# Two-layer transformer trunk with dilated and latent attention and an MLP

A Trainium2 kernel in Tile, and a series of changes to it. Each change is traced through the code, then its result is given.

The kernel keeps the activations feature-major in eight resident `xT` tiles and runs two layers over them: a modulated norm, four pairs of dilated heads, four pairs of latent heads, the output projection and an MLP in groups of hidden blocks. Each matmul weight is loaded by `SY` into `raw`, rounded by `A` into `wh` and its remainder formed by `G` into `wl`, so that `mm3` rebuilds a nearly fp32 product from three float32r matmuls in PSUM. In layer 0 `make_bias` writes the distance bias of every dilated head to the DRAM tile `bias_d`, and `head` loads it block by block in both layers. Buffers come from tags with a fixed number of slots; a tile takes its slot at its first write and gives it up after its last access. The scheduler derives the waits for data from the recorded reads and writes, so slot counts and code order help decide whether the kernel can be built.

## The inputs

The reference program's inputs, by name, type and shape:

~~~text
x: float32 [1, 512, 1024]
c: float32 [1, 1024]
positions: int32 [1, 512]
w_mod: float32 [2, 1024, 6144]
b_mod: float32 [2, 6144]
g_norm_mix: float32 [2, 1024]
w_in: float32 [2, 1024, 1952]
g_q_dil: float32 [2, 64]
g_k_dil: float32 [2, 64]
g_cq: float32 [2, 256]
w_q_up: float32 [2, 256, 768]
g_ckv: float32 [2, 128]
w_kv_up: float32 [2, 128, 1024]
g_q_nope: float32 [2, 64]
g_q_rope: float32 [2, 32]
g_k_nope: float32 [2, 64]
g_k_rope: float32 [2, 32]
w_out: float32 [2, 1024, 1024]
g_norm_mlp: float32 [2, 1024]
w_mlp_in: float32 [2, 1024, 4096]
w_mlp_out: float32 [2, 4096, 1024]
~~~

## The kernel

This version passes the check below.

~~~python
import math
from contextlib import ExitStack
import numpy as np
import concourse.bass as bass
import concourse.tile as tile
from concourse import mybir
from concourse._compat import with_exitstack
F32 = mybir.dt.float32
F32R = mybir.dt.float32r
I32 = mybir.dt.int32
AF = mybir.ActivationFunctionType
OP = mybir.AluOpType
AX = mybir.AxisListType
L = 2
D = 1024
S = 512
H = 8
EPS = 1e-6
NQ, NR = 64, 32
W_C = 416
CFGS = ((128, 1), (512, 4), (2048, 16))
SLOPES = [2.0 ** (-8.0 * (h + 1) / H) for h in range(H)]
C_BMOD, C_GMIX, C_GMLP, C_GQD, C_GKD, C_GCQ, C_GCKV, C_GQN, C_GKN, N_COL = 0, 48, 56, 64, 65, 66, 68, 69, 70, 71
@with_exitstack
def trunk(ctx: ExitStack, tc: tile.TileContext, a):
    nc = tc.nc
    V, A, G, T, SY = nc.vector, nc.scalar, nc.gpsimd, nc.tensor, nc.sync
    const = ctx.enter_context(tc.tile_pool(name="const", bufs=1))
    pool = ctx.enter_context(tc.tile_pool(name="pool", bufs=1))
    psum = ctx.enter_context(tc.tile_pool(name="psum", bufs=1, space=bass.MemoryType.PSUM))
    dram = ctx.enter_context(tc.tile_pool(name="dram", bufs=1, space=bass.MemoryType.DRAM))
    uid = [0]
    def nm(p):
        uid[0] += 1
        return f"{p}{uid[0]}"
    BUFS = dict(h=8, qk=8, ot=8, pt=4, zz=3, raw=2, wh=4, wl=4, P=3, b=2, s=2, o=1, st=12, mm=4, sc=2, tr=2)
    def t4(tag, shape, dt=F32R):
        return pool.tile(list(shape), dt, tag=tag, bufs=BUFS[tag], name=nm(tag))
    def s2(shape=(128, 512), dt=F32, tag="s"):
        return pool.tile(list(shape), dt, tag=tag, bufs=BUFS[tag], name=nm(tag))
    def small(n, name="t"):
        return pool.tile([128, n], F32, tag="st", bufs=BUFS["st"], name=nm(name))
    def ps(tag, shape=(128, 512)):
        return psum.tile(list(shape), F32, tag=tag, bufs=BUFS[tag], name=nm(tag))
    def f(ap):
        return ap.bitcast(F32)
    def rot(i):
        return const.tile([128, 4, 2, 16], F32, tag=f"rot{i}", name=nm("rot"))
    def col(n, name):
        return const.tile([128, n], F32, name=nm(name))
    posc = const.tile([128, 4], I32, name="posc")
    SY.dma_start(posc, a["pos"].rearrange("(t p) -> p t", p=128))
    cs = col(8, "cs")
    SY.dma_start(cs, a["c"].rearrange("(p k) -> p k", k=8))
    inv = col(16, "inv")
    SY.dma_start(inv, bass.AP(tensor=a["inv"].tensor, offset=a["inv"].offset, ap=[[0, 128], [1, 16]]))
    pf = col(4, "pf")
    V.tensor_copy(pf, posc)
    ang = const.tile([128, 4, 16], F32, name="ang")
    for t in range(4):
        V.tensor_scalar(ang[:, t], inv, pf[:, t:t + 1], None, op0=OP.mult)
    kf = const.tile([128, 4, 16], F32, name="kf")
    V.tensor_scalar(kf, ang, 1.0 / (2 * math.pi), 12582912.0, op0=OP.mult, op1=OP.add)
    V.tensor_scalar(kf, kf, 12582912.0, None, op0=OP.subtract)
    c1 = 6.28125
    c2 = float(np.float32(np.round((2 * math.pi - c1) * 2.0 ** 20) / 2.0 ** 20))
    c3 = 2 * math.pi - c1 - c2
    for cc in (c1, c2, c3):
        V.scalar_tensor_tensor(ang, kf, -cc, ang, op0=OP.mult, op1=OP.add)
    PI_ = 3.1415925
    V.tensor_scalar(ang, ang, PI_, -PI_, op0=OP.min, op1=OP.max)
    V.scalar_tensor_tensor(kf, ang, -1.0, ang, op0=OP.mult, op1=OP.max)
    V.tensor_scalar(kf, kf, -1.0, math.pi / 2, op0=OP.mult, op1=OP.add)
    sin = const.tile([128, 4, 16], F32, name="sin")
    cos = const.tile([128, 4, 16], F32, name="cos")
    A.activation(sin, ang, AF.Sin)
    A.activation(cos, kf, AF.Sin)
    pre = A.preload_act_table_set("natural_log_exp_and_others")
    tc.keep_in_program_order(pre)
    ctx.enter_context(tc.issue_after(pre.ins))
    e = small(8)
    A.activation(e, cs, AF.Exp, scale=-1.0)
    V.tensor_scalar(e, e, 1.0, None, op0=OP.add)
    V.reciprocal(e, e)
    V.tensor_tensor(cs, cs, e, op=OP.mult)
    csd = dram.tile([128, 8], F32, name="csd")
    SY.dma_start(csd, cs)
    cb = const.tile([128, D], F32, name="cb")
    csr = csd.rearrange("p k -> (p k)")
    SY.dma_start(cb, bass.AP(tensor=csr.tensor, offset=csr.offset, ap=[[0, 128], [1, D]]))
    modc = [col(48, f"mod{l}") for l in range(L)]
    cols = [col(N_COL, f"cols{l}") for l in range(L)]
    for l in range(L):
        SY.dma_start(cols[l], a["cols"][l])
    def mod_block(l, i, early=False):
        w = t4(("qk", "ot")[i % 2] if early else "zz", [128, D], F32)
        SY.dma_start(w, a["wmod"][l, i])
        V.scalar_tensor_tensor(w, w, 1.0, cb, op0=OP.mult, op1=OP.mult, accum_out=modc[l][:, i:i + 1])
    def mod_done(l, i0, i1):
        V.tensor_tensor(modc[l][:, i0:i1], modc[l][:, i0:i1], cols[l][:, C_BMOD + i0:C_BMOD + i1], op=OP.add)
    amix = [col(8, f"am{l}") for l in range(L)]
    amlp = [col(8, f"al{l}") for l in range(L)]
    def mod_norm(l, second, early=False):
        b0 = 24 * second
        for i in range(16):
            mod_block(l, b0 + i, early)
        mod_done(l, b0, b0 + 16)
        dst = (amlp if second else amix)[l]
        g0 = C_GMLP if second else C_GMIX
        V.scalar_tensor_tensor(dst, modc[l][:, b0 + 8:b0 + 16], 1.0, cols[l][:, g0:g0 + 8],
                               op0=OP.add, op1=OP.mult)
    def mod_gate(l, second):
        b0 = 24 * second + 16
        for i in range(8):
            mod_block(l, b0 + i)
        mod_done(l, b0, b0 + 8)
    xT = [const.tile([128, S], F32, name=f"x{j}") for j in range(8)]
    for j in range(8):
        SY.dma_start(xT[j], a["xT"][j])
    ident = const.tile([128, 128], F32, name="ident")
    ones = const.tile([128, 128], F32, name="ones")
    SY.dma_start(ident, a["ident"])
    V.memset(ones, 1.0)
    mod_norm(0, 0, True)
    def rsqrt_tiny(v, n):
        y, t = small(n), small(n)
        A.activation(t, v, AF.Ln)
        A.activation(y, t, AF.Exp, scale=-0.5)
        V.tensor_tensor(t, v, y, op=OP.mult)
        V.scalar_tensor_tensor(t, t, -0.5, y, op0=OP.mult, op1=OP.mult)
        V.scalar_tensor_tensor(y, t, 1.5, y, op0=OP.add, op1=OP.mult)
        return y
    def load_split(src, n, shape=None, hi_eng=None, lo_eng=None):
        raw = pool.tile([128, 1024], F32, tag="raw", bufs=BUFS["raw"], name=nm("raw"))[:, :n]
        hi = pool.tile([128, 1024], F32R, tag="wh", bufs=BUFS["wh"], name=nm("wh"))[:, :n]
        lo = pool.tile([128, 1024], F32R, tag="wl", bufs=BUFS["wl"], name=nm("wl"))[:, :n]
        SY.dma_start(raw, src)
        A.activation(hi, raw, AF.Copy)
        (lo_eng or G).tensor_tensor(lo, raw, f(hi), op=OP.subtract)
        return hi, lo
    def mm3(out, sh, sl, mh, ml, first, last):
        T.matmul(out, sh, mh, start=first, stop=False)
        T.matmul(out, sl, mh, start=False, stop=False)
        T.matmul(out, sh, ml, start=False, stop=last)
    HALF = [slice(0, 256), slice(256, 512)]
    def norm(hf, A_, b_, hh, hl):
        w1_, w2_ = s2([128, 2, 256], tag="P"), s2([128, 2, 256], tag="P")
        acc, v, y, t = w1_[:, 0], w1_[:, 1], w2_[:, 0], w2_[:, 1]
        for j in range(8):
            if j == 0:
                A.activation(acc, xT[j][:, hf], AF.Square)
            else:
                sq = s2([128, 256])
                A.activation(sq, xT[j][:, hf], AF.Square)
                V.tensor_tensor(acc, acc, sq, op=OP.add)
        p = ps("mm")[:, :256]
        T.matmul(p, ones, acc, start=True, stop=True)
        V.tensor_scalar(v, p, 1.0 / D, EPS, op0=OP.mult, op1=OP.add)
        A.activation(t, v, AF.Ln)
        A.activation(y, t, AF.Exp, scale=-0.5)
        V.tensor_tensor(t, v, y, op=OP.mult)
        V.scalar_tensor_tensor(t, t, -0.5, y, op0=OP.mult, op1=OP.mult)
        V.scalar_tensor_tensor(y, t, 1.5, y, op0=OP.add, op1=OP.mult)
        for j in range(8):
            u = s2([128, 256], tag="b")
            V.scalar_tensor_tensor(u, xT[j][:, hf], A_[:, j:j + 1], y, op0=OP.mult, op1=OP.mult)
            hi, lo = hh[j // 2][:, j % 2, hf], hl[j // 2][:, j % 2, hf]
            A.activation(hi, u, AF.Identity, bias=b_[:, j:j + 1])
            V.scalar_tensor_tensor(lo, u, b_[:, j:j + 1], f(hi), op0=OP.add, op1=OP.subtract)
    def new_h():
        hh, hl = [], []
        for i in range(4):
            hh.append(t4("h", [128, 2, S]))
            hl.append(t4("h", [128, 2, S]))
        return hh, hl
    bias_d = dram.tile([4, 8, 128, S], F32, name="bias")
    def make_bias():
        posr = t4("ot", [128, S], I32)
        SY.dma_start(posr, bass.AP(tensor=a["pos"].tensor, offset=a["pos"].offset, ap=[[0, 128], [1, S]]))
        hl16 = []
        for src, n in ((posr, S), (posc, 4)):
            it = t4("ot", [128, 2, n], I32)
            ft = t4("ot", [128, 2, n], F32)
            V.tensor_scalar(it[:, 0], src, 16, None, op0=OP.arith_shift_right)
            V.tensor_scalar(it[:, 1], src, 65535, None, op0=OP.bitwise_and)
            V.tensor_copy(ft, it)
            hl16.append((ft[:, 0], ft[:, 1]))
        (rh, rl), (ch, cl) = hl16
        for qb in range(4):
            ln = t4("ot", [128, S], F32)
            SY.dma_start(ln, a["lnc"][qb])
            d, d2 = t4("ot", [128, S], F32), t4("ot", [128, S], F32)
            V.tensor_scalar(d, rh, ch[:, qb:qb + 1], None, op0=OP.subtract)
            V.tensor_scalar(d2, rl, cl[:, qb:qb + 1], None, op0=OP.subtract)
            V.scalar_tensor_tensor(d, d, 65536.0, d2, op0=OP.mult, op1=OP.add)
            V.scalar_tensor_tensor(d, d, -1.0, d, op0=OP.mult, op1=OP.max)
            for h in range(8):
                b = s2()
                V.scalar_tensor_tensor(b, d, SLOPES[h], ln, op0=OP.mult, op1=OP.add)
                SY.dma_start(bias_d[qb, h], b)
    def head(h, hd, score, bias, vals, o):
        pt = [(t4("pt", [128, 4, 256]), t4("pt", [128, 4, 256])) for _ in range(2)]
        for qb in range(4):
            sc = ps("sc")
            score(hd, sc, qb)
            m, l_, r_ = small(1), small(1), small(1)
            P = s2(tag="P")
            if bias:
                b = s2(tag="b")
                SY.dma_start(b, bias_d[qb, h])
                V.tensor_tensor_reduce(P, sc, b, op0=OP.add, op1=OP.min, scale=1.0, scalar=3e38, accum_out=m)
                A.activation(P, P, AF.Exp, bias=m, scale=-1.0, accum_out=l_)
            else:
                V.tensor_reduce(m, sc, axis=AX.X, op=OP.max, negate=True)
                A.activation(P, sc, AF.Exp, bias=m, scale=1.0, accum_out=l_)
            V.reciprocal(r_, l_)
            G.tensor_scalar(P, P, r_, 0.0, op0=OP.mult, op1=OP.add)
            tr = ps("tr", (128, 4, 128))
            for kc in range(4):
                T.transpose(tr[:, kc], P[:, kc * 128:(kc + 1) * 128], ident)
            c0 = (qb % 2) * 128
            hi, lo = (t[:, :, c0:c0 + 128] for t in pt[qb // 2])
            A.activation(hi, tr, AF.Copy)
            V.tensor_tensor(lo, tr, f(hi), op=OP.subtract)
        po = ps("mm")
        for qh in range(2):
            for kc in range(4):
                for w in range(2):
                    T.matmul(po[:, HALF[qh]], vals(hd, kc), pt[qh][w][:, kc], start=(kc == 0 and w == 0), stop=(kc == 3 and w == 1))
        lo = s2()
        r = slice(64 * hd, 64 * hd + 64)
        A.activation(lo[0:64], po[64:128], AF.Copy)
        V.tensor_tensor(o[r], po[0:64], lo[0:64], op=OP.add)
    hh, hl = new_h()
    for hf in HALF:
        norm(hf, amix[0], modc[0][:, 0:8], hh, hl)
    for l in range(L):
        cl = cols[l]
        def hx(t, k, c0, c1):
            return t[k // 2][:, k % 2, c0:c1]
        OT = []
        sm = (NQ + NR) ** -0.5
        kcol, mcol = col(1, "kcol"), col(1, "mcol")
        V.tensor_tensor(kcol, cl[:, C_GQD:C_GQD + 1], cl[:, C_GKD:C_GKD + 1], op=OP.mult)
        V.tensor_scalar(kcol, kcol, -(64.0 ** -0.5), None, op0=OP.mult)
        V.memset(mcol, sm)
        V.tensor_tensor(mcol[:64], cl[:64, C_GQN:C_GQN + 1], cl[:64, C_GKN:C_GKN + 1], op=OP.mult)
        V.tensor_scalar(mcol[:64], mcol[:64], sm, None, op0=OP.mult)
        def group(src, n):
            ws = []
            for i in range(4):
                hi, lo = load_split(src[i], 2 * n)
                ws.append((hi.rearrange("p (k n) -> p k n", k=2), lo.rearrange("p (k n) -> p k n", k=2)))
            for half in range(2):
                banks = [ps("mm")[:, :n] for _ in range(2)]
                for k in range(8):
                    for t in range(2):
                        c0 = half * 256 + t * 128
                        mm3(banks[t], hx(hh, k, c0, c0 + 128), hx(hl, k, c0, c0 + 128),
                            ws[k // 2][0][:, k % 2], ws[k // 2][1][:, k % 2], k == 0, k == 7)
                yield half, banks
        def dil_prep(pr):
            QS, KH, KL = (t4("qk", [128, 2, S]) for _ in range(3))
            VD = t4("qk", [128, 4, 2, 2, 64])
            for half, banks in group(a["win"][l, pr], 384):
                v = small(8)
                for t in range(2):
                    sq = s2([128, 4, 64])
                    A.activation(sq.rearrange("p h d -> p (h d)"), banks[t][:, 0:256], AF.Square)
                    V.tensor_reduce(v[:, 4 * t:4 * t + 4], sq, axis=AX.X, op=OP.add)
                V.tensor_scalar(v, v, 1.0 / 64, EPS, op0=OP.mult, op1=OP.add)
                rs = rsqrt_tiny(v, 8)
                dq = t4("zz", [128, 2, 4, 2, 64], F32)
                for t in range(2):
                    V.tensor_tensor(dq[:, t], banks[t][:, 0:256].rearrange("p (h o d) -> p h o d", h=4, o=1).to_broadcast([128, 4, 2, 64]),
                                    rs[:, 4 * t:4 * t + 4].rearrange("p (h o d) -> p h o d", o=1, d=1).to_broadcast([128, 4, 2, 64]),
                                    op=OP.mult)
                    src = banks[t][:, 256:384].rearrange("p (h d) -> p h d", h=2)
                    vt = VD[:, 2 * half + t]
                    A.activation(vt[:, :, 0], src, AF.Copy)
                    V.tensor_tensor(vt[:, :, 1], src, f(vt[:, :, 0]), op=OP.subtract)
                for is_k in range(2):
                    tr = ps("tr", (128, 2, 2, 128))
                    for hd in range(2):
                        for t in range(2):
                            T.transpose(tr[:, hd, t], dq[:, t, 2 * is_k + hd].rearrange("p a b -> p (a b)"), ident)
                    src = tr.rearrange("p h t c -> p h (t c)")
                    if is_k:
                        kh, kl = KH[:, :, HALF[half]], KL[:, :, HALF[half]]
                        A.activation(kh, src, AF.Copy, scale=kcol)
                        V.scalar_tensor_tensor(kl, src, kcol, f(kh), op0=OP.mult, op1=OP.subtract)
                    else:
                        q = QS[:, :, HALF[half]]
                        A.activation(q, src, AF.Copy)
                        V.tensor_tensor(q[64:128], src[64:128], f(q[64:128]), op=OP.subtract)
            def score(hd, sc, qb):
                q = QS[:, hd, qb * 128:(qb + 1) * 128]
                T.matmul(sc, q, KH[:, hd], start=True, stop=False)
                T.matmul(sc, q, KL[:, hd], start=False, stop=True)
            return score, lambda hd, kc: VD[:, kc, hd].rearrange("p a b -> p (a b)")
        def rope_tables(src, is_k):
            g = col(NR, "gr")
            SY.dma_start(g, bass.AP(tensor=src.tensor, offset=src.offset, ap=[[0, 128], [1, NR]]))
            C = rot(2 * is_k)
            Sn = rot(2 * is_k + 1)
            ga = g[:, 0:16].rearrange("p (o d) -> p o d", o=1).to_broadcast([128, 4, 16])
            gb = g[:, 16:32].rearrange("p (o d) -> p o d", o=1).to_broadcast([128, 4, 16])
            V.tensor_tensor(C[:, :, 0], cos, ga, op=OP.mult)
            V.tensor_tensor(C[:, :, 1], cos, gb, op=OP.mult)
            V.tensor_tensor(Sn[:, :, 0], sin, gb, op=OP.mult)
            V.tensor_scalar(Sn[:, :, 0], Sn[:, :, 0], -1.0, None, op0=OP.mult)
            V.tensor_tensor(Sn[:, :, 1], sin, ga, op=OP.mult)
            return C, Sn
        def latent():
            kr = const.tile([128, 4, NR], F32, tag="kr", name=nm("kr"))
            cn = [t4("ot", [128, 2, 384], F32) for _ in range(2)]
            for half, banks in group(a["winc"][l], W_C):
                sq = s2()
                v = small(6)
                for t in range(2):
                    for i, (c0, c1_) in enumerate(((0, 256), (256, 384), (384, 416))):
                        A.activation(sq[:, c0:c1_], banks[t][:, c0:c1_], AF.Square, scale=(c1_ - c0) ** -0.5,
                                     accum_out=v[:, 3 * t + i:3 * t + i + 1])
                V.tensor_scalar(v, v, EPS, None, op0=OP.add)
                rs = rsqrt_tiny(v, 6)
                for t in range(2):
                    r_ = rs[:, 3 * t:3 * t + 3]
                    V.tensor_scalar(cn[half][:, t, 0:256], banks[t][:, 0:256], r_[:, 0:1], None, op0=OP.mult)
                    V.tensor_scalar(cn[half][:, t, 256:384], banks[t][:, 256:384], r_[:, 1:2], None, op0=OP.mult)
                    V.tensor_scalar(kr[:, 2 * half + t], banks[t][:, 384:416], r_[:, 2:3], None, op0=OP.mult)
            CT = []
            for i in range(3):
                tr = ps("tr", (128, 4, 128))
                for tb in range(4):
                    T.transpose(tr[:, tb], cn[tb // 2][:, tb % 2, i * 128:(i + 1) * 128], ident)
                ct = t4("ot", [128, 2, S])
                src = tr.rearrange("p t c -> p (t c)")
                g = cl[:, C_GCQ + i:C_GCQ + i + 1]
                A.activation(ct[:, 0], src, AF.Copy, scale=g)
                V.scalar_tensor_tensor(ct[:, 1], src, g, f(ct[:, 0]), op0=OP.mult, op1=OP.subtract)
                CT.append(ct)
            Cq, Sq = rope_tables(a["gqr"][l], 0)
            Ck, Sk = rope_tables(a["gkr"][l], 1)
            krot = rot(4)
            kv_ = kr.rearrange("p t (a d) -> p t a d", a=2)
            t1 = s2([128, 4, 2, 16])
            G.tensor_tensor(krot, kv_, Ck, op=OP.mult)
            G.tensor_tensor(t1[:, :, 0], kv_[:, :, 1], Sk[:, :, 0], op=OP.mult)
            G.tensor_tensor(t1[:, :, 1], kv_[:, :, 0], Sk[:, :, 1], op=OP.mult)
            G.tensor_tensor(krot, krot, t1, op=OP.add)
            return CT, Cq, Sq, krot
        def mla_prep(pr, lat):
            CT, Cq, Sq, krot = lat
            wh, wl = load_split(a["wup"][l, pr], 640)
            QH, QL, MH, ML = (t4("qk" if pr == 2 else "h", [128, 2, S]) for _ in range(4))
            VM = t4("qk", [128, 4, 2, 2, 64])
            for half in range(2):
                v = small(12)
                banks = []
                for t in range(2):
                    tb = 2 * half + t
                    tk = slice(tb * 128, tb * 128 + 128)
                    bk = ps("mm")[:, :448]
                    banks.append(bk)
                    mm3(bk[:, 0:256], CT[2][:, 0, tk], CT[2][:, 1, tk], wh[:, 384:640], wl[:, 384:640], True, True)
                    for k in range(2):
                        mm3(bk[:, 256:448], CT[k][:, 0, tk], CT[k][:, 1, tk], wh[:, k * 192:(k + 1) * 192],
                            wl[:, k * 192:(k + 1) * 192], k == 0, k == 1)
                    sq = s2([128, 320])
                    A.activation(sq, bk[:, 128:448], AF.Square)
                    V.tensor_reduce(v[:, 4 * t:4 * t + 4], sq[:, 0:256].rearrange("p (h d) -> p h d", h=4), axis=AX.X, op=OP.add)
                    V.tensor_reduce(v[:, 8 + 2 * t:10 + 2 * t], sq[:, 256:320].rearrange("p (h d) -> p h d", h=2), axis=AX.X, op=OP.add)
                V.tensor_scalar(v[:, 0:8], v[:, 0:8], 1.0 / NQ, EPS, op0=OP.mult, op1=OP.add)
                V.tensor_scalar(v[:, 8:12], v[:, 8:12], 1.0 / NR, EPS, op0=OP.mult, op1=OP.add)
                rs = rsqrt_tiny(v, 12)
                n96 = t4("zz", [128, 2, 4, 96], F32)
                for t in range(2):
                    tb = 2 * half + t
                    bk = banks[t]
                    src = bk[:, 0:128].rearrange("p (h d) -> p h d", h=2)
                    vt = VM[:, tb]
                    A.activation(vt[:, :, 0], src, AF.Copy)
                    V.tensor_tensor(vt[:, :, 1], src, f(vt[:, :, 0]), op=OP.subtract)
                    n9 = n96[:, t]
                    V.tensor_tensor(n9[:, :, 0:64], bk[:, 128:384].rearrange("p (h d) -> p h d", h=4),
                                    rs[:, 4 * t:4 * t + 4].rearrange("p (h o) -> p h o", o=1).to_broadcast([128, 4, 64]), op=OP.mult)
                    xr = s2([128, 2, 2, 32])
                    V.tensor_tensor(xr[:, 0], bk[:, 384:448].rearrange("p (h d) -> p h d", h=2),
                                    rs[:, 8 + 2 * t:10 + 2 * t].rearrange("p (h o) -> p h o", o=1).to_broadcast([128, 2, 32]), op=OP.mult)
                    x0 = xr[:, 0].rearrange("p h (a d) -> p h a d", a=2)
                    x1 = xr[:, 1].rearrange("p h (a d) -> p h a d", a=2)
                    def tb4(t_):
                        return t_.rearrange("p (o d) -> p o d", o=1).to_broadcast([128, 2, 16])
                    for i in range(2):
                        G.tensor_tensor(x1[:, :, i], x0[:, :, 1 - i], tb4(Sq[:, tb, i]), op=OP.mult)
                    for i in range(2):
                        G.tensor_tensor(x0[:, :, i], x0[:, :, i], tb4(Cq[:, tb, i]), op=OP.mult)
                    G.tensor_tensor(n9[:, 2:4, 64:96], xr[:, 0], xr[:, 1], op=OP.add)
                    G.tensor_copy(n9[:, 0:2, 64:96], krot[:, tb].rearrange("p (o a) d -> p o (a d)", o=1).to_broadcast([128, 2, 32]))
                for is_k in range(2):
                    tr = ps("tr", (128, 2, 2, 128))
                    for hd in range(2):
                        for t in range(2):
                            T.transpose(tr[:96, hd, t], n96[:, t, (0 if is_k else 2) + hd], ident)
                    src = tr.rearrange("p h t c -> p h (t c)")[:96]
                    dh, dl = (MH, ML) if is_k else (QH, QL)
                    dh, dl = dh[:96, :, HALF[half]], dl[:96, :, HALF[half]]
                    if is_k:
                        A.activation(dh, src, AF.Copy, scale=mcol[:96])
                        V.scalar_tensor_tensor(dl, src, mcol[:96], f(dh), op0=OP.mult, op1=OP.subtract)
                    else:
                        A.activation(dh, src, AF.Copy)
                        V.tensor_tensor(dl, src, f(dh), op=OP.subtract)
            def score(hd, sc, qb):
                qs = slice(qb * 128, (qb + 1) * 128)
                mm3(sc, QH[:96, hd, qs], QL[:96, hd, qs], MH[:96, hd], ML[:96, hd], True, True)
            return score, lambda hd, kc: VM[:, kc, hd].rearrange("p a b -> p (a b)")
        def heads(pr, bias, prepared):
            score, vals = prepared
            o = s2(tag="o")
            for hd in range(2):
                head(2 * pr + hd, hd, score, bias, vals, o)
            ot = t4("ot", [128, 2, S])
            A.activation(ot[:, 0], o, AF.Copy)
            G.tensor_tensor(ot[:, 1], o, f(ot[:, 0]), op=OP.subtract)
            OT.append(ot)
        gt1 = modc[l][:, 16:24]
        def add_x(j, hf, p, gt):
            V.scalar_tensor_tensor(xT[j][:, hf], p, gt[:, j:j + 1], xT[j][:, hf], op0=OP.mult, op1=OP.add)
        def out_tile(half, jj):
            hi, lo = load_split(a["wout"][l, half, jj], 1024)
            return (hi.rearrange("p (j k m) -> p j k m", j=2, k=4), lo.rearrange("p (j k m) -> p j k m", j=2, k=4))
        def out_dil(i):
            for jj in (2 * i, 2 * i + 1):
                wh, wl = out_tile(0, jj)
                for j2 in range(2):
                    p = ps("mm")
                    for k in range(4):
                        mm3(p, wh[:, j2, k], wl[:, j2, k], OT[k][:, 0], OT[k][:, 1], k == 0, k == 3)
                    add_x(2 * jj + j2, slice(0, S), p, gt1)
        p = dil_prep(0)
        if l == 0:
            make_bias()
        heads(0, True, p)
        heads(1, True, dil_prep(1))
        lat = latent()
        heads(2, True, dil_prep(2))
        mod_gate(l, 0)
        p = dil_prep(3)
        m0 = mla_prep(0, lat)
        heads(3, True, p)
        out_dil(0)
        heads(0, False, m0)
        out_dil(1)
        heads(1, False, mla_prep(1, lat))
        heads(2, False, mla_prep(2, lat))
        heads(3, False, mla_prep(3, lat))
        mod_norm(l, 1)
        h2h, h2l = new_h()
        wo = [out_tile(1, jj) for jj in range(4)]
        for hf in HALF:
            for j in range(8):
                wh, wl = wo[j // 2]
                p = ps("mm")[:, :256]
                for k in range(4):
                    mm3(p, wh[:, j % 2, k], wl[:, j % 2, k], OT[4 + k][:, 0, hf], OT[4 + k][:, 1, hf], k == 0, k == 3)
                add_x(j, hf, p, gt1)
            norm(hf, amlp[l], modc[l][:, 24:32], h2h, h2l)
        mod_gate(l, 1)
        gt2 = modc[l][:, 40:48]
        if l + 1 < L:
            mod_norm(l + 1, 0)
            hh, hl = new_h()
        def mlp1_post(p, hf, r2):
            n = hf.stop - hf.start
            r, q = s2([128, n], tag="P"), s2([128, n])
            A.activation(r, p, AF.Relu)
            V.tensor_tensor(q, r, r, op=OP.mult)
            A.activation(r2[:, 0, hf], r, AF.Square)
            V.tensor_tensor(r2[:, 1, hf], q, f(r2[:, 0, hf]), op=OP.subtract)
        def w1_tile(i):
            return tuple(t.rearrange("p (k m) -> p k m", k=8) for t in load_split(a["w1"][l, i], 1024))
        R2 = {}
        def mlp1(i, hf, w):
            n = hf.stop - hf.start
            p = ps("mm")[:, :n]
            for k in range(8):
                mm3(p, w[0][:, k], w[1][:, k], hx(h2h, k, hf.start, hf.stop), hx(h2l, k, hf.start, hf.stop), k == 0, k == 7)
            mlp1_post(p, hf, R2[i])
        FULL = slice(0, S)
        for grp in ((0, 8), (8, 16), (16, 24), (24, 28), (28, 32)):
            rng = range(*grp)
            for i in rng:
                R2[i] = t4(("qk", "ot")[i % 2], [128, 2, S])
            if grp[0] == 0:
                ws = [w1_tile(i) for i in range(4)]
                for hf in HALF:
                    for i in range(4):
                        mlp1(i, hf, ws[i])
                rest = range(4, 8)
            else:
                rest = rng
            for i in rest:
                mlp1(i, FULL, w1_tile(i))
            if grp[1] - grp[0] == 8:
                for j in range(8):
                    w = tuple(t.rearrange("p (k m) -> p k m", k=8) for t in load_split(a["w2a"][l, grp[0] // 8, j], 1024))
                    p = ps("mm")
                    for k in range(8):
                        r2 = R2[grp[0] + k]
                        mm3(p, w[0][:, k], w[1][:, k], r2[:, 0], r2[:, 1], k == 0, k == 7)
                    add_x(j, FULL, p, gt2)
            else:
                gi = (grp[0] - 24) // 4
                ws = []
                for hf in ((FULL,) if gi == 0 else HALF):
                    n = hf.stop - hf.start
                    for j in range(8):
                        if j % 2 == 0 and len(ws) < 4:
                            ws.append(tuple(t.rearrange("p (j k m) -> p j k m", j=2, k=4)
                                            for t in load_split(a["w2b"][l, gi, j // 2], 1024)))
                        w = ws[j // 2]
                        p = ps("mm")[:, :n]
                        for k in range(4):
                            r2 = R2[grp[0] + k]
                            mm3(p, w[0][:, j % 2, k], w[1][:, j % 2, k], r2[:, 0, hf], r2[:, 1, hf], k == 0, k == 3)
                        add_x(j, hf, p, gt2)
                        if gi == 1 and l == L - 1:
                            SY.dma_start(a["out"][j][:, hf], xT[j][:, hf])
                    if gi == 1 and l + 1 < L:
                        norm(hf, amix[l + 1], modc[l + 1][:, 0:8], hh, hl)
def _layout(i):
    g = {k: np.ascontiguousarray(np.asarray(v)) for k, v in i.items()}
    ct = np.ascontiguousarray
    f32 = np.float32
    r = {}
    r["xT"] = ct(g["x"][0].T).reshape(8, 128, S)
    r["c"] = g["c"][0]
    r["pos"] = g["positions"][0]
    r["wmod"] = ct(g["w_mod"].transpose(0, 2, 1)).reshape(L, 48, 128, D)
    def cols(v):
        return v.reshape(L, -1, 128).transpose(0, 2, 1)
    def pad(v):
        return np.concatenate([v, np.zeros((L, 128 - v.shape[1]), f32)], 1)[:, :, None]
    def twice(v):
        return np.concatenate([v, v], 1)[:, :, None]
    r["cols"] = ct(np.concatenate([
        cols(g["b_mod"]), cols(g["g_norm_mix"]), cols(g["g_norm_mlp"]), twice(g["g_q_dil"]), twice(g["g_k_dil"]),
        cols(g["g_cq"]), cols(g["g_ckv"]), pad(g["g_q_nope"]), pad(g["g_k_nope"])], 2))
    w = g["w_in"].reshape(L, 4, 2, 128, -1)
    r["win"] = ct(w[..., :1536].reshape(L, 4, 2, 128, 3, 4, 128).transpose(0, 5, 1, 3, 2, 4, 6)).reshape(L, 4, 4, 128, 768)
    r["winc"] = ct(w[..., 1536:].transpose(0, 1, 3, 2, 4)).reshape(L, 4, 128, 2 * W_C)
    q = g["w_q_up"].reshape(L, 2, 128, 4, 2, 96)
    q = np.concatenate([q[..., :64].reshape(L, 2, 128, 4, 128), q[..., 64:].reshape(L, 2, 128, 4, 64)], -1)
    kv = g["w_kv_up"].reshape(L, 128, 4, 2, 128)
    kv = np.concatenate([kv[..., 64:].reshape(L, 128, 4, 128), kv[..., :64].reshape(L, 128, 4, 128)], -1)
    r["wup"] = ct(np.concatenate([q.transpose(0, 3, 2, 1, 4).reshape(L, 4, 128, 384), kv.transpose(0, 2, 1, 3)], -1))
    r["gqr"], r["gkr"] = g["g_q_rope"], g["g_k_rope"]
    r["wout"] = ct(g["w_out"].reshape(L, 2, 4, 128, 4, 2, 128).transpose(0, 1, 4, 3, 5, 2, 6)).reshape(L, 2, 4, 128, 1024)
    r["w1"] = ct(g["w_mlp_in"].reshape(L, 8, 128, 32, 128).transpose(0, 3, 2, 1, 4)).reshape(L, 32, 128, 1024)
    w2 = g["w_mlp_out"]
    r["w2a"] = ct(w2[:, :3072].reshape(L, 3, 8, 128, 8, 128).transpose(0, 1, 4, 3, 2, 5)).reshape(L, 3, 8, 128, 1024)
    r["w2b"] = ct(w2[:, 3072:].reshape(L, 2, 4, 128, 4, 2, 128).transpose(0, 1, 4, 3, 5, 2, 6)).reshape(L, 2, 4, 128, 1024)
    r["ident"] = np.eye(128, dtype=f32)
    rel = np.abs(np.arange(S)[:, None] - np.arange(S)[None, :])
    n = sum(((rel % d == 0) & (rel // d <= wd // (2 * d))).astype(int) for wd, d in CFGS)
    r["lnc"] = np.where(n > 0, -np.log(np.maximum(n, 1)), 1e30).astype(f32).reshape(4, 128, S)
    r["inv"] = (np.float32(10000.0) ** (-np.arange(16, dtype=f32) / np.float32(16))).astype(f32)
    return r
def kernel(**inputs):
    import concourse.bacc as bacc
    from concourse.bass_utils import run_bass_kernel_spmd
    nc = bacc.Bacc("TRN2", target_bir_lowering=False, num_devices=1)
    arrays, aps = {}, {}
    for name, v in _layout(inputs).items():
        arrays[f"in_{name}_dram"] = v
        aps[name] = nc.dram_tensor(f"in_{name}_dram", v.shape, mybir.dt.from_np(v.dtype), kind="ExternalInput").ap()
    aps["out"] = nc.dram_tensor("out_0_dram", (8, 128, S), F32, kind="ExternalOutput").ap()
    with tile.TileContext(nc) as tc:
        trunk(tc, aps)
    r = run_bass_kernel_spmd(nc, [arrays], core_ids=[0])
    return np.ascontiguousarray(r.results[0]["out_0_dram"].reshape(D, S).T)[None]
~~~

## The check

Each version is built for the chip and then run in the instruction-level simulator with its race detector on. The run must end, and the outputs must be finite and agree with the reference within bounds. A version can fail by a data race (a PSUM bank conflict among them), a semaphore race, a deadlock, NaN or inf, wrong values, a read of memory that it has not written, or a refusal by the build. The simulator fills memory that was never written with NaN and refuses most reads of bytes that still belong to an earlier tile. Tile gives a tile its slot at its first write; tiles of one tag take their slots in the order in which the code first writes them, while other ready work may be reordered; a deadlock over slots is found when the kernel is built.

## Change 1, to the kernel above

~~~diff
--- before.py
+++ after.py
@@ -114,6 +114,36 @@
         for i in range(8):
             mod_block(l, b0 + i)
         mod_done(l, b0, b0 + 8)
+    bias_d = [dram.tile([2, 128, 2, S], F32, name=f"bias{h}") for h in range(8)]
+    def make_bias():
+        posr = t4("ot", [128, S], I32)
+        SY.dma_start(posr, bass.AP(tensor=a["pos"].tensor, offset=a["pos"].offset, ap=[[0, 128], [1, S]]))
+        ln = [t4("ot", [128, 2, S], F32) for _ in range(2)]
+        for i in range(2):
+            SY.dma_start(ln[i], a["lnc"][i])
+        hl16 = []
+        for src, n in ((posr, S), (posc, 4)):
+            it = t4("ot", [128, 2, n], I32)
+            ft = t4("ot", [128, 2, n], F32) if n > 4 else col(8, "pcf").rearrange("p (a b) -> p a b", a=2)
+            V.tensor_scalar(it[:, 0], src, 16, None, op0=OP.arith_shift_right)
+            V.tensor_scalar(it[:, 1], src, 65535, None, op0=OP.bitwise_and)
+            V.tensor_copy(ft, it)
+            hl16.append((ft[:, 0], ft[:, 1]))
+        (rh, rl), (ch, cl) = hl16
+        dist = [t4("ot", [128, 2, S], F32) for _ in range(2)]
+        for qb in range(4):
+            d = dist[qb // 2][:, qb % 2]
+            d2 = s2()
+            V.tensor_scalar(d, rh, ch[:, qb:qb + 1], None, op0=OP.subtract)
+            V.tensor_scalar(d2, rl, cl[:, qb:qb + 1], None, op0=OP.subtract)
+            V.scalar_tensor_tensor(d, d, 65536.0, d2, op0=OP.mult, op1=OP.add)
+            V.scalar_tensor_tensor(d, d, -1.0, d, op0=OP.mult, op1=OP.max)
+        for h in range(8):
+            for i in range(2):
+                b = t4("ot", [128, 2, S], F32)
+                A.activation(b, dist[i], AF.Copy, scale=SLOPES[h])
+                G.tensor_tensor(b, b, ln[i], op=OP.add)
+                SY.dma_start(bias_d[h][i], b)
     xT = [const.tile([128, S], F32, name=f"x{j}") for j in range(8)]
     for j in range(8):
         SY.dma_start(xT[j], a["xT"][j])
@@ -122,6 +152,7 @@
     SY.dma_start(ident, a["ident"])
     V.memset(ones, 1.0)
     mod_norm(0, 0, True)
+    make_bias()
     def rsqrt_tiny(v, n):
         y, t = small(n), small(n)
         A.activation(t, v, AF.Ln)
@@ -162,7 +193,7 @@
         V.scalar_tensor_tensor(t, t, -0.5, y, op0=OP.mult, op1=OP.mult)
         V.scalar_tensor_tensor(y, t, 1.5, y, op0=OP.add, op1=OP.mult)
         for j in range(8):
-            u = s2([128, 256], tag="b")
+            u = t4("b", [128, 256], F32)
             V.scalar_tensor_tensor(u, xT[j][:, hf], A_[:, j:j + 1], y, op0=OP.mult, op1=OP.mult)
             hi, lo = hh[j // 2][:, j % 2, hf], hl[j // 2][:, j % 2, hf]
             A.activation(hi, u, AF.Identity, bias=b_[:, j:j + 1])
@@ -173,31 +204,6 @@
             hh.append(t4("h", [128, 2, S]))
             hl.append(t4("h", [128, 2, S]))
         return hh, hl
-    bias_d = dram.tile([4, 8, 128, S], F32, name="bias")
-    def make_bias():
-        posr = t4("ot", [128, S], I32)
-        SY.dma_start(posr, bass.AP(tensor=a["pos"].tensor, offset=a["pos"].offset, ap=[[0, 128], [1, S]]))
-        hl16 = []
-        for src, n in ((posr, S), (posc, 4)):
-            it = t4("ot", [128, 2, n], I32)
-            ft = t4("ot", [128, 2, n], F32)
-            V.tensor_scalar(it[:, 0], src, 16, None, op0=OP.arith_shift_right)
-            V.tensor_scalar(it[:, 1], src, 65535, None, op0=OP.bitwise_and)
-            V.tensor_copy(ft, it)
-            hl16.append((ft[:, 0], ft[:, 1]))
-        (rh, rl), (ch, cl) = hl16
-        for qb in range(4):
-            ln = t4("ot", [128, S], F32)
-            SY.dma_start(ln, a["lnc"][qb])
-            d, d2 = t4("ot", [128, S], F32), t4("ot", [128, S], F32)
-            V.tensor_scalar(d, rh, ch[:, qb:qb + 1], None, op0=OP.subtract)
-            V.tensor_scalar(d2, rl, cl[:, qb:qb + 1], None, op0=OP.subtract)
-            V.scalar_tensor_tensor(d, d, 65536.0, d2, op0=OP.mult, op1=OP.add)
-            V.scalar_tensor_tensor(d, d, -1.0, d, op0=OP.mult, op1=OP.max)
-            for h in range(8):
-                b = s2()
-                V.scalar_tensor_tensor(b, d, SLOPES[h], ln, op0=OP.mult, op1=OP.add)
-                SY.dma_start(bias_d[qb, h], b)
     def head(h, hd, score, bias, vals, o):
         pt = [(t4("pt", [128, 4, 256]), t4("pt", [128, 4, 256])) for _ in range(2)]
         for qb in range(4):
@@ -206,9 +212,10 @@
             m, l_, r_ = small(1), small(1), small(1)
             P = s2(tag="P")
             if bias:
-                b = s2(tag="b")
-                SY.dma_start(b, bias_d[qb, h])
-                V.tensor_tensor_reduce(P, sc, b, op0=OP.add, op1=OP.min, scale=1.0, scalar=3e38, accum_out=m)
+                if qb % 2 == 0:
+                    b = t4("b", [128, 2, S], F32)
+                    SY.dma_start(b, bias_d[h][qb // 2])
+                V.tensor_tensor_reduce(P, sc, b[:, qb % 2], op0=OP.add, op1=OP.min, scale=1.0, scalar=3e38, accum_out=m)
                 A.activation(P, P, AF.Exp, bias=m, scale=-1.0, accum_out=l_)
             else:
                 V.tensor_reduce(m, sc, axis=AX.X, op=OP.max, negate=True)
@@ -439,8 +446,6 @@
                         mm3(p, wh[:, j2, k], wl[:, j2, k], OT[k][:, 0], OT[k][:, 1], k == 0, k == 3)
                     add_x(2 * jj + j2, slice(0, S), p, gt1)
         p = dil_prep(0)
-        if l == 0:
-            make_bias()
         heads(0, True, p)
         heads(1, True, dil_prep(1))
         lat = latent()
@@ -564,7 +569,7 @@
     r["ident"] = np.eye(128, dtype=f32)
     rel = np.abs(np.arange(S)[:, None] - np.arange(S)[None, :])
     n = sum(((rel % d == 0) & (rel // d <= wd // (2 * d))).astype(int) for wd, d in CFGS)
-    r["lnc"] = np.where(n > 0, -np.log(np.maximum(n, 1)), 1e30).astype(f32).reshape(4, 128, S)
+    r["lnc"] = ct(np.where(n > 0, -np.log(np.maximum(n, 1)), 1e30).astype(f32).reshape(2, 2, 128, S).transpose(0, 2, 1, 3))
     r["inv"] = (np.float32(10000.0) ** (-np.arange(16, dtype=f32) / np.float32(16))).astype(f32)
     return r
 def kernel(**inputs):
~~~

The change builds the bias before the first `norm`, in eight paired DRAM tiles from a re-laid-out `lnc`, and lets `head` load two query blocks into one `b` tile. Two things are to be checked: whether the slots of all tags fit an SBUF partition with `b` at `[128, 2, S]`, and whether `lnc`, `bias_d` and `b[:, qb % 2]` agree on which rows each block holds.

Each tag takes its slot count times its largest tile. Per partition `h`, `qk` and `ot` take 32 KiB each, `pt`, `wh` and `wl` 16 each, `zz` 12, `raw` 8, `P` 6, `s` 4 and `o` 2. A `b` tile of `[128, 2, S]` is 4,096 bytes, so two slots take 8 KiB. The sum is 184 KiB, and twelve `st` slots come on top.

`const` holds eight `xT` tiles (16 KiB), `cb` (4), five `rot` tables (2.5), and `ident`, `ones`, `ang`, `kf`, `sin` and `cos` (2): 24.5 KiB before `kr` and its small columns. The Trainium skill, in "SBUF — State Buffer", puts the usable part of a partition at 208 KiB. That leaves less than 183.5 KiB for a pool that needs more than 184.

The layouts agree: `a["lnc"][i]` pairs row blocks 2i and 2i+1, `dist[qb // 2][:, qb % 2]` pairs them alike, and `b[:, qb % 2]` picks the same block. That place holds, but the build refuses `pool` before any load is issued.

Verdict: the build refuses it.

Result: the version was refused by the build.

~~~text
ValueError: Not enough space for pool "pool" with 184.75 kb per partition, max_allocated=0 in MemoryType.SB. There was 180.96875 kb per partition left
  Pool allocated at kernel.py:29
  line 585, in kernel: trunk(tc, aps)
~~~

## Change 2, to the kernel above

~~~diff
--- before.py
+++ after.py
@@ -445,16 +445,23 @@
         heads(1, True, dil_prep(1))
         lat = latent()
         heads(2, True, dil_prep(2))
+        heads(3, True, dil_prep(3))
+        for pr in range(4):
+            heads(pr, False, mla_prep(pr, lat))
         mod_gate(l, 0)
-        p = dil_prep(3)
-        m0 = mla_prep(0, lat)
-        heads(3, True, p)
-        out_dil(0)
-        heads(0, False, m0)
-        out_dil(1)
-        heads(1, False, mla_prep(1, lat))
-        heads(2, False, mla_prep(2, lat))
-        heads(3, False, mla_prep(3, lat))
+        gt1 = modc[l][:, 16:24]
+        def add_x(j, hf, p, gt):
+            V.scalar_tensor_tensor(xT[j][:, hf], p, gt[:, j:j + 1], xT[j][:, hf], op0=OP.mult, op1=OP.add)
+        def out_tile(half, jj):
+            hi, lo = load_split(a["wout"][l, half, jj], 1024)
+            return (hi.rearrange("p (j k m) -> p j k m", j=2, k=4), lo.rearrange("p (j k m) -> p j k m", j=2, k=4))
+        for jj in range(4):
+            wh, wl = out_tile(0, jj)
+            for j2 in range(2):
+                p = ps("mm")
+                for k in range(4):
+                    mm3(p, wh[:, j2, k], wl[:, j2, k], OT[k][:, 0], OT[k][:, 1], k == 0, k == 3)
+                add_x(2 * jj + j2, slice(0, S), p, gt1)
         mod_norm(l, 1)
         h2h, h2l = new_h()
         wo = [out_tile(1, jj) for jj in range(4)]
~~~

The change runs all eight `heads` calls before `mod_gate(l, 0)` and puts the first half of the output projection, written inline, after them. Two things are to be checked: whether the `modc` columns behind `gt1` are complete before `add_x` reads them, and whether the eight `ot` slots hold every `OT` and `CT` tile that is still to be read at each first write.

`gt1` is the slice `modc[l][:, 16:24]`. `mod_gate(l, 0)` fills it through eight `accum_out` columns and `mod_done`, and stands in the code before the first `add_x`, so those reads are ordered after the writes. This place holds.

`ot` has eight slots. Three hold `CT` until the last `mm3` of `mla_prep(3, lat)`. Four hold the dilated `OT` tiles, last read by the inline projection. `heads(0, False, ...)` takes the eighth, last read after `wo` is loaded. The next latent `heads` call needs a ninth for `A.activation(ot[:, 0], o, AF.Copy)`.

Until that copy runs, the call keeps the only `o` slot, so the third latent call cannot write `o[r]`. Its two heads hold two `mm` slots with `po` and both `s` slots with `lo`. The last `mla_prep` fills the other two `mm` slots with `bk` and has no `s` slot for `sq` to read them. Its second half, which finishes `CT`, and the projection's `p`, which finishes the dilated tiles, come later in `mm` order. No `ot` slot is ever freed, and the circle closes.

Verdict: it deadlocks.

Result: the version deadlocked.

~~~text
DeadlockException: Deadlock detected!
Tile rot1777_8119 (needed by I-8121, InstTensorTensor from kernel.py::308) is waiting for a slot of tag 'rot0' of pool 'const' (bufs=1); all of that tag's slots are held by rot370_1487.
Tile rot1778_8120 (needed by I-8123, InstTensorTensor from kernel.py::310) is waiting for a slot of tag 'rot1' of pool 'const' (bufs=1); all of that tag's slots are held by rot371_1488.
Tile ot776_3060 (needed by I-3061, InstActivation from kernel.py::424) is waiting for a slot of tag 'ot' of pool 'pool' (bufs=8); all of that tag's slots are held by ot229_875, ot335_1287, ot364_1466, ot366_1474, ot368_1482, ot482_1918, ot588_2330, ot682_2695.
[cut]
~~~

## Change 3, to the kernel above

~~~diff
--- before.py
+++ after.py
@@ -33,7 +33,7 @@
     def nm(p):
         uid[0] += 1
         return f"{p}{uid[0]}"
-    BUFS = dict(h=8, qk=8, ot=8, pt=4, zz=3, raw=2, wh=4, wl=4, P=3, b=2, s=2, o=1, st=12, mm=4, sc=2, tr=2)
+    BUFS = dict(h=8, qk=8, ot=8, pt=4, zz=2, raw=2, wh=4, wl=4, P=3, b=2, s=2, o=1, st=12, mm=4, sc=2, tr=2)
     def t4(tag, shape, dt=F32R):
         return pool.tile(list(shape), dt, tag=tag, bufs=BUFS[tag], name=nm(tag))
     def s2(shape=(128, 512), dt=F32, tag="s"):
@@ -114,6 +114,36 @@
         for i in range(8):
             mod_block(l, b0 + i)
         mod_done(l, b0, b0 + 8)
+    bias_d = [dram.tile([2, 128, 2, S], F32, name=f"bias{h}") for h in range(8)]
+    def make_bias():
+        posr = t4("ot", [128, S], I32)
+        SY.dma_start(posr, bass.AP(tensor=a["pos"].tensor, offset=a["pos"].offset, ap=[[0, 128], [1, S]]))
+        ln = [t4("ot", [128, 2, S], F32) for _ in range(2)]
+        for i in range(2):
+            SY.dma_start(ln[i], a["lnc"][i])
+        hl16 = []
+        for src, n in ((posr, S), (posc, 4)):
+            it = t4("ot", [128, 2, n], I32)
+            ft = t4("ot", [128, 2, n], F32) if n > 4 else col(8, "pcf").rearrange("p (a b) -> p a b", a=2)
+            V.tensor_scalar(it[:, 0], src, 16, None, op0=OP.arith_shift_right)
+            V.tensor_scalar(it[:, 1], src, 65535, None, op0=OP.bitwise_and)
+            V.tensor_copy(ft, it)
+            hl16.append((ft[:, 0], ft[:, 1]))
+        (rh, rl), (ch, cl) = hl16
+        dist = [t4("ot", [128, 2, S], F32) for _ in range(2)]
+        for qb in range(4):
+            d = dist[qb // 2][:, qb % 2]
+            d2 = s2()
+            V.tensor_scalar(d, rh, ch[:, qb:qb + 1], None, op0=OP.subtract)
+            V.tensor_scalar(d2, rl, cl[:, qb:qb + 1], None, op0=OP.subtract)
+            V.scalar_tensor_tensor(d, d, 65536.0, d2, op0=OP.mult, op1=OP.add)
+            V.scalar_tensor_tensor(d, d, -1.0, d, op0=OP.mult, op1=OP.max)
+        for h in range(8):
+            for i in range(2):
+                b = t4("ot", [128, 2, S], F32)
+                A.activation(b, dist[i], AF.Copy, scale=SLOPES[h])
+                G.tensor_tensor(b, b, ln[i], op=OP.add)
+                SY.dma_start(bias_d[h][i], b)
     xT = [const.tile([128, S], F32, name=f"x{j}") for j in range(8)]
     for j in range(8):
         SY.dma_start(xT[j], a["xT"][j])
@@ -122,6 +152,7 @@
     SY.dma_start(ident, a["ident"])
     V.memset(ones, 1.0)
     mod_norm(0, 0, True)
+    make_bias()
     def rsqrt_tiny(v, n):
         y, t = small(n), small(n)
         A.activation(t, v, AF.Ln)
@@ -173,31 +204,6 @@
             hh.append(t4("h", [128, 2, S]))
             hl.append(t4("h", [128, 2, S]))
         return hh, hl
-    bias_d = dram.tile([4, 8, 128, S], F32, name="bias")
-    def make_bias():
-        posr = t4("ot", [128, S], I32)
-        SY.dma_start(posr, bass.AP(tensor=a["pos"].tensor, offset=a["pos"].offset, ap=[[0, 128], [1, S]]))
-        hl16 = []
-        for src, n in ((posr, S), (posc, 4)):
-            it = t4("ot", [128, 2, n], I32)
-            ft = t4("ot", [128, 2, n], F32)
-            V.tensor_scalar(it[:, 0], src, 16, None, op0=OP.arith_shift_right)
-            V.tensor_scalar(it[:, 1], src, 65535, None, op0=OP.bitwise_and)
-            V.tensor_copy(ft, it)
-            hl16.append((ft[:, 0], ft[:, 1]))
-        (rh, rl), (ch, cl) = hl16
-        for qb in range(4):
-            ln = t4("ot", [128, S], F32)
-            SY.dma_start(ln, a["lnc"][qb])
-            d, d2 = t4("ot", [128, S], F32), t4("ot", [128, S], F32)
-            V.tensor_scalar(d, rh, ch[:, qb:qb + 1], None, op0=OP.subtract)
-            V.tensor_scalar(d2, rl, cl[:, qb:qb + 1], None, op0=OP.subtract)
-            V.scalar_tensor_tensor(d, d, 65536.0, d2, op0=OP.mult, op1=OP.add)
-            V.scalar_tensor_tensor(d, d, -1.0, d, op0=OP.mult, op1=OP.max)
-            for h in range(8):
-                b = s2()
-                V.scalar_tensor_tensor(b, d, SLOPES[h], ln, op0=OP.mult, op1=OP.add)
-                SY.dma_start(bias_d[qb, h], b)
     def head(h, hd, score, bias, vals, o):
         pt = [(t4("pt", [128, 4, 256]), t4("pt", [128, 4, 256])) for _ in range(2)]
         for qb in range(4):
@@ -206,9 +212,10 @@
             m, l_, r_ = small(1), small(1), small(1)
             P = s2(tag="P")
             if bias:
-                b = s2(tag="b")
-                SY.dma_start(b, bias_d[qb, h])
-                V.tensor_tensor_reduce(P, sc, b, op0=OP.add, op1=OP.min, scale=1.0, scalar=3e38, accum_out=m)
+                if qb % 2 == 0:
+                    b = t4("b", [128, 2, S], F32)
+                    SY.dma_start(b, bias_d[h][qb // 2])
+                V.tensor_tensor_reduce(P, sc, b[:, qb % 2], op0=OP.add, op1=OP.min, scale=1.0, scalar=3e38, accum_out=m)
                 A.activation(P, P, AF.Exp, bias=m, scale=-1.0, accum_out=l_)
             else:
                 V.tensor_reduce(m, sc, axis=AX.X, op=OP.max, negate=True)
@@ -439,8 +446,6 @@
                         mm3(p, wh[:, j2, k], wl[:, j2, k], OT[k][:, 0], OT[k][:, 1], k == 0, k == 3)
                     add_x(2 * jj + j2, slice(0, S), p, gt1)
         p = dil_prep(0)
-        if l == 0:
-            make_bias()
         heads(0, True, p)
         heads(1, True, dil_prep(1))
         lat = latent()
@@ -564,7 +569,7 @@
     r["ident"] = np.eye(128, dtype=f32)
     rel = np.abs(np.arange(S)[:, None] - np.arange(S)[None, :])
     n = sum(((rel % d == 0) & (rel // d <= wd // (2 * d))).astype(int) for wd, d in CFGS)
-    r["lnc"] = np.where(n > 0, -np.log(np.maximum(n, 1)), 1e30).astype(f32).reshape(4, 128, S)
+    r["lnc"] = ct(np.where(n > 0, -np.log(np.maximum(n, 1)), 1e30).astype(f32).reshape(2, 2, 128, S).transpose(0, 2, 1, 3))
     r["inv"] = (np.float32(10000.0) ** (-np.arange(16, dtype=f32) / np.float32(16))).astype(f32)
     return r
 def kernel(**inputs):
~~~

The change builds the bias before the first `norm` in eight paired DRAM tiles, loads two query blocks per `b` tile, and lowers `zz` from three slots to two. Two things are to be checked: whether the tiles of `make_bias` get their `ot` slots in first-write order, and whether all tags fit an SBUF partition with the larger `b` slots and two `zz` slots.

The odd blocks of `mod_norm(0, 0, True)` each leave `ot` after one `scalar_tensor_tensor`. `make_bias` then first writes `posr`, `ln[0]`, `ln[1]`, `it`, `ft`, the second `it`, `dist[0]` and `dist[1]`: eight tiles for eight slots, since the second `ft` is the `const` column `pcf`. When the sixteen `b` tiles begin, `posr`, both `it` and `ft` have had their last reads. `ln` and `dist` keep four slots and the `b` tiles rotate through four, each leaving after its `A`, `G` and store. No first write waits for a later tile.

`b` takes 8 KiB and `zz` 8. With `h`, `qk`, `ot` at 96, `pt`, `wh`, `wl` at 48, `raw` 8, `P` 6, `s` 4, `o` 2 and twelve 64-byte `st` slots, `pool` needs 180.75 KiB. `const` needs 26.9 (`xT` 16, `cb` 4, `rot` 2.5), so about 207.6 of the 208 usable KiB given by the Trainium skill's "SBUF — State Buffer" are taken. Two `zz` slots suffice: every `dq`, `n96` and `mod_block` tile is finished in code order before the next begins.

Verdict: it passes the check.

Result: the version passed the check.

## Change 4, on top of change 3

~~~diff
--- before.py
+++ after.py
@@ -21,6 +21,7 @@
 CFGS = ((128, 1), (512, 4), (2048, 16))
 SLOPES = [2.0 ** (-8.0 * (h + 1) / H) for h in range(H)]
 C_BMOD, C_GMIX, C_GMLP, C_GQD, C_GKD, C_GCQ, C_GCKV, C_GQN, C_GKN, N_COL = 0, 48, 56, 64, 65, 66, 68, 69, 70, 71
+MARK = lambda lab: None
 @with_exitstack
 def trunk(ctx: ExitStack, tc: tile.TileContext, a):
     nc = tc.nc
@@ -33,7 +34,8 @@
     def nm(p):
         uid[0] += 1
         return f"{p}{uid[0]}"
-    BUFS = dict(h=8, qk=8, ot=8, pt=4, zz=2, raw=2, wh=4, wl=4, P=3, b=2, s=2, o=1, st=12, mm=4, sc=2, tr=2)
+    BUFS = dict(h=8, qk=8, ot=8, pt=4, zz=2, wm=1, raw=2, wh=4, wl=4, P=3, b=2, s=2, o=1, st=9, hs=9,
+                mm=3, sc=2, tr=2, pv=1)
     def t4(tag, shape, dt=F32R):
         return pool.tile(list(shape), dt, tag=tag, bufs=BUFS[tag], name=nm(tag))
     def s2(shape=(128, 512), dt=F32, tag="s"):
@@ -175,6 +177,7 @@
         T.matmul(out, sh, ml, start=False, stop=last)
     HALF = [slice(0, 256), slice(256, 512)]
     def norm(hf, A_, b_, hh, hl):
+        MARK('norm')
         w1_, w2_ = s2([128, 2, 256], tag="P"), s2([128, 2, 256], tag="P")
         acc, v, y, t = w1_[:, 0], w1_[:, 1], w2_[:, 0], w2_[:, 1]
         for j in range(8):
@@ -209,13 +212,12 @@
         for qb in range(4):
             sc = ps("sc")
             score(hd, sc, qb)
-            m, l_, r_ = small(1), small(1), small(1)
+            m, l_, r_ = (small(1, "hs") for _ in range(3))
             P = s2(tag="P")
             if bias:
-                if qb % 2 == 0:
-                    b = t4("b", [128, 2, S], F32)
-                    SY.dma_start(b, bias_d[h][qb // 2])
-                V.tensor_tensor_reduce(P, sc, b[:, qb % 2], op0=OP.add, op1=OP.min, scale=1.0, scalar=3e38, accum_out=m)
+                b = s2(tag="b")
+                SY.dma_start(b, bias_d[h][qb // 2][:, qb % 2])
+                V.tensor_tensor_reduce(P, sc, b, op0=OP.add, op1=OP.min, scale=1.0, scalar=3e38, accum_out=m)
                 A.activation(P, P, AF.Exp, bias=m, scale=-1.0, accum_out=l_)
             else:
                 V.tensor_reduce(m, sc, axis=AX.X, op=OP.max, negate=True)
@@ -229,15 +231,14 @@
             hi, lo = (t[:, :, c0:c0 + 128] for t in pt[qb // 2])
             A.activation(hi, tr, AF.Copy)
             V.tensor_tensor(lo, tr, f(hi), op=OP.subtract)
-        po = ps("mm")
+        po = ps("pv")
         for qh in range(2):
             for kc in range(4):
                 for w in range(2):
                     T.matmul(po[:, HALF[qh]], vals(hd, kc), pt[qh][w][:, kc], start=(kc == 0 and w == 0), stop=(kc == 3 and w == 1))
-        lo = s2()
         r = slice(64 * hd, 64 * hd + 64)
-        A.activation(lo[0:64], po[64:128], AF.Copy)
-        V.tensor_tensor(o[r], po[0:64], lo[0:64], op=OP.add)
+        A.activation(o[r], po[64:128], AF.Copy)
+        V.tensor_tensor(o[r], po[0:64], o[r], op=OP.add)
     hh, hl = new_h()
     for hf in HALF:
         norm(hf, amix[0], modc[0][:, 0:8], hh, hl)
@@ -423,6 +424,7 @@
                 mm3(sc, QH[:96, hd, qs], QL[:96, hd, qs], MH[:96, hd], ML[:96, hd], True, True)
             return score, lambda hd, kc: VM[:, kc, hd].rearrange("p a b -> p (a b)")
         def heads(pr, bias, prepared):
+            MARK(f'heads{pr}{bias}')
             score, vals = prepared
             o = s2(tag="o")
             for hd in range(2):
@@ -438,6 +440,7 @@
             hi, lo = load_split(a["wout"][l, half, jj], 1024)
             return (hi.rearrange("p (j k m) -> p j k m", j=2, k=4), lo.rearrange("p (j k m) -> p j k m", j=2, k=4))
         def out_dil(i):
+            MARK('out_dil')
             for jj in (2 * i, 2 * i + 1):
                 wh, wl = out_tile(0, jj)
                 for j2 in range(2):
@@ -446,9 +449,9 @@
                         mm3(p, wh[:, j2, k], wl[:, j2, k], OT[k][:, 0], OT[k][:, 1], k == 0, k == 3)
                     add_x(2 * jj + j2, slice(0, S), p, gt1)
         p = dil_prep(0)
+        lat = latent()
         heads(0, True, p)
         heads(1, True, dil_prep(1))
-        lat = latent()
         heads(2, True, dil_prep(2))
         mod_gate(l, 0)
         p = dil_prep(3)
@@ -462,6 +465,7 @@
         heads(3, False, mla_prep(3, lat))
         mod_norm(l, 1)
         h2h, h2l = new_h()
+        MARK('wout')
         wo = [out_tile(1, jj) for jj in range(4)]
         for hf in HALF:
             for j in range(8):
@@ -495,6 +499,7 @@
         FULL = slice(0, S)
         for grp in ((0, 8), (8, 16), (16, 24), (24, 28), (28, 32)):
             rng = range(*grp)
+            MARK('mlp')
             for i in rng:
                 R2[i] = t4(("qk", "ot")[i % 2], [128, 2, S])
             if grp[0] == 0:
~~~

The change resizes the `st` and `mm` tags, gives `po` its own `pv` bank, loads `b` per query block, combines `po` halves through `o[r]`, and moves `latent()` before `heads(0, True, p)`. Two things are to be checked: whether nine `st` and three `mm` slots serve all their tiles in first-write order, and whether the in-place `V.tensor_tensor` on `o[r]` adds matching rows of both `po` halves.

`small` always passes `tag="st"`, so `small(1, "hs")` changes a name only, and `m`, `l_`, `r_` share nine slots with `v`, `t`, `y`. In code order each trio has its last read before the next is first written, so at most three are live. In `mm`, `group` and `mla_prep` hold two banks and every other user one `p`, since `po` uses `pv`, whose one slot each `po` leaves in code order before the next is written: two of three slots. The PSUM banks are 3 + 2 + 2 + 1 = 8. With `latent()` earlier, three `CT` and five `OT` tiles fill `ot` exactly before `out_dil(1)` ends four.

`vals` flattens high and low parts of 64 columns, so `po` row i holds the high part and row 64 + i the low part of one output. `A.activation(o[r], po[64:128], AF.Copy)` places the low rows at `64 * hd`, and `V.tensor_tensor(o[r], po[0:64], o[r], op=OP.add)` adds them element by element over themselves. Only one input lies in PSUM, the limit in the Trainium skill's "PSUM — Partial Sum Buffer". The load `bias_d[h][qb // 2][:, qb % 2]` selects row block `qb`.

Verdict: it passes the check.

Result: the version passed the check.

## Change 5, on top of change 4

~~~diff
--- before.py
+++ after.py
@@ -255,6 +255,7 @@
         V.tensor_tensor(mcol[:64], cl[:64, C_GQN:C_GQN + 1], cl[:64, C_GKN:C_GKN + 1], op=OP.mult)
         V.tensor_scalar(mcol[:64], mcol[:64], sm, None, op0=OP.mult)
         def group(src, n):
+            MARK('group')
             ws = []
             for i in range(4):
                 hi, lo = load_split(src[i], 2 * n)
@@ -288,7 +289,7 @@
                     A.activation(vt[:, :, 0], src, AF.Copy)
                     V.tensor_tensor(vt[:, :, 1], src, f(vt[:, :, 0]), op=OP.subtract)
                 for is_k in range(2):
-                    tr = ps("tr", (128, 2, 2, 128))
+                    tr = ps("mm", (128, 2, 2, 128))
                     for hd in range(2):
                         for t in range(2):
                             T.transpose(tr[:, hd, t], dq[:, t, 2 * is_k + hd].rearrange("p a b -> p (a b)"), ident)
@@ -321,7 +322,7 @@
             return C, Sn
         def latent():
             kr = const.tile([128, 4, NR], F32, tag="kr", name=nm("kr"))
-            cn = [t4("ot", [128, 2, 384], F32) for _ in range(2)]
+            cn = [t4("zz", [128, 2, 384], F32) for _ in range(2)]
             for half, banks in group(a["winc"][l], W_C):
                 sq = s2()
                 v = small(6)
@@ -338,7 +339,7 @@
                     V.tensor_scalar(kr[:, 2 * half + t], banks[t][:, 384:416], r_[:, 2:3], None, op0=OP.mult)
             CT = []
             for i in range(3):
-                tr = ps("tr", (128, 4, 128))
+                tr = ps("mm", (128, 4, 128))
                 for tb in range(4):
                     T.transpose(tr[:, tb], cn[tb // 2][:, tb % 2, i * 128:(i + 1) * 128], ident)
                 ct = t4("ot", [128, 2, S])
@@ -358,6 +359,7 @@
             G.tensor_tensor(krot, krot, t1, op=OP.add)
             return CT, Cq, Sq, krot
         def mla_prep(pr, lat):
+            MARK(f'mprep{pr}')
             CT, Cq, Sq, krot = lat
             wh, wl = load_split(a["wup"][l, pr], 640)
             QH, QL, MH, ML = (t4("qk" if pr == 2 else "h", [128, 2, S]) for _ in range(4))
@@ -406,7 +408,7 @@
                     G.tensor_tensor(n9[:, 2:4, 64:96], xr[:, 0], xr[:, 1], op=OP.add)
                     G.tensor_copy(n9[:, 0:2, 64:96], krot[:, tb].rearrange("p (o a) d -> p o (a d)", o=1).to_broadcast([128, 2, 32]))
                 for is_k in range(2):
-                    tr = ps("tr", (128, 2, 2, 128))
+                    tr = ps("mm", (128, 2, 2, 128))
                     for hd in range(2):
                         for t in range(2):
                             T.transpose(tr[:96, hd, t], n96[:, t, (0 if is_k else 2) + hd], ident)
~~~

The change takes the transpose tiles of `dil_prep`, `latent` and `mla_prep` from `mm` instead of `tr`, moves `cn` from `ot` to `zz`, and adds `MARK` calls. Two things are to be checked: whether both `cn` tiles can keep the two `zz` slots until their last transpose, and whether each transpose tile finds a free slot among three `mm` slots shared with `banks`.

A `zz` slot is 4,096 bytes and a `cn` tile of `[128, 2, 384]` needs 3,072. The `zz` tiles in front of `latent` are the two `dq` of `dil_prep(0)`, whose transposes all stand earlier in the code. `cn[0]` is first written in half 0, `cn[1]` in half 1, and both are read until the transposes of the third `CT`. Between those points `latent` writes no other `zz` tile; the next is a `dq` of `dil_prep(1)`. Two live tiles meet two slots.

In a half of `dil_prep` or `mla_prep` two `mm` banks are live. Their last readers stand in the second `for t in range(2)` of `mla_prep` and in the `dq` loop of `dil_prep`, both before `for is_k in range(2)`. Each transpose tile is 512 floats, one 2 KiB bank, and is read by its copy and its difference before the next is first written. In `latent` the three follow both halves. So at most two of three slots hold unfinished tiles, and every wait is for reads earlier in the code.

Verdict: it passes the check.

Result: the version passed the check.
